# A change to a kernel

A Trainium2 kernel in raw Bass. Each change is traced through the code before it is run; then its result is given, and at the end why.

## The inputs

From the reference program:

~~~python
D_MODEL = 1024
BATCH = 1
SEQ = 512
DEPTH = 2
HEAD_DIM = 64
A_GROUPS = ((128, 1), (512, 4), (2048, 16))
A_HEADS_PER_GROUP = 4
A_N_GROUPS = len(A_GROUPS)
A_WIDTH = A_N_GROUPS * A_HEADS_PER_GROUP * HEAD_DIM
A_OUT = A_HEADS_PER_GROUP * HEAD_DIM
BLK = 128
B_CHUNK = 128
B_GROUPS = 4
B_WIDTH = 512
B_GROUP_DIM = B_WIDTH // B_GROUPS
C_WINDOWS = (2, 4, 8, 16)
C_GROUPS = len(C_WINDOWS)
C_WIDTH = 512
C_GROUP_DIM = C_WIDTH // C_GROUPS
N_BRANCH = 3
D_FF = 2816
EPS = 1e-6
Q_OFF = 0
K_OFF = Q_OFF + A_WIDTH
V_OFF = K_OFF + A_WIDTH
UB_OFF = V_OFF + A_WIDTH
VB_OFF = UB_OFF + B_WIDTH
C_OFF = VB_OFF + B_WIDTH
G_OFF = C_OFF + C_WIDTH
IN_WIDTH = G_OFF + N_BRANCH * D_MODEL
kernel_name = "hybrid_dilated_gmlp_pool_macaron"
_drawn_inputs = setup_inputs
def setup_inputs(seed: int = 0) -> dict:
    key = jax.random.key(seed)
    ks = jax.random.split(key, 32)
    f32 = jnp.float32
    nrm = lambda k, shape, fan_in: jax.random.normal(k, shape, f32) * (fan_in ** -0.5)
    gain = lambda k, shape: 1.0 + 0.05 * jax.random.normal(k, shape, f32)
    small = lambda k, shape: 0.01 * jax.random.normal(k, shape, f32)
    L = DEPTH
    return {
        "x": jax.random.normal(ks[0], (BATCH, SEQ, D_MODEL), f32),
        "ffn1_norm": gain(ks[1], (L, D_MODEL)),
        "ffn1_w_gate": nrm(ks[2], (L, D_MODEL, D_FF), D_MODEL),
        "ffn1_w_up": nrm(ks[3], (L, D_MODEL, D_FF), D_MODEL),
        "ffn1_w_down": nrm(ks[4], (L, D_FF, D_MODEL), D_FF),
        "mix_norm": gain(ks[5], (L, D_MODEL)),
        "w_in": nrm(ks[6], (L, D_MODEL, IN_WIDTH), D_MODEL),
        "b_gate": small(ks[7], (L, N_BRANCH * D_MODEL)),
        "b_ln_g": gain(ks[8], (L, B_WIDTH)),
        "b_ln_b": small(ks[9], (L, B_WIDTH)),
        "b_w_s": nrm(ks[10], (L, B_GROUPS, B_CHUNK, B_CHUNK), B_CHUNK),
        "b_b_s": gain(ks[11], (L, B_GROUPS, B_CHUNK)),
        "c_w": nrm(ks[12], (L, C_GROUPS, C_GROUP_DIM, C_GROUP_DIM), C_GROUP_DIM),
        "c_scale": gain(ks[13], (L, C_GROUPS, C_GROUP_DIM)),
        "w_proj_a": nrm(ks[14], (L, A_OUT, D_MODEL), A_OUT),
        "w_proj_b": nrm(ks[15], (L, B_WIDTH, D_MODEL), B_WIDTH),
        "w_proj_c": nrm(ks[16], (L, C_WIDTH, D_MODEL), C_WIDTH),
        "w_out": nrm(ks[17], (L, D_MODEL, D_MODEL), D_MODEL),
        "ffn2_norm": gain(ks[18], (L, D_MODEL)),
        "ffn2_w_gate": nrm(ks[19], (L, D_MODEL, D_FF), D_MODEL),
        "ffn2_w_up": nrm(ks[20], (L, D_MODEL, D_FF), D_MODEL),
        "ffn2_w_down": nrm(ks[21], (L, D_FF, D_MODEL), D_FF),
        "final_norm": gain(ks[22], (D_MODEL,)),
    }
def setup_inputs(seed=0):
    import zlib
    import numpy as np
    out = dict(_drawn_inputs(seed))
    spreads = {}
    factors = {'b_gate': 8.0,
     'b_ln_g': 4.196,
     'b_ln_b': 31.628,
     'b_b_s': 2.793,
     'c_scale': 2.969,
     'ffn2_norm': 3.483}
    for name, (base, spread) in spreads.items():
        noise = np.random.default_rng([zlib.crc32(name.encode()), seed]).standard_normal(out[name].shape)
        drawn = base * np.exp(spread * noise) if base else spread * noise
        out[name] = __import__('jax').numpy.asarray(drawn.astype(out[name].dtype))
    for name, factor in factors.items():
        out[name] = (out[name] * factor).astype(out[name].dtype)
    return out
~~~

## The kernel

This version passes the check below. Parts that the changes do not touch are left out, as marked.

~~~python
from contextlib import ExitStack, contextmanager
import concourse.bass as bass
from concourse import mybir
F32 = mybir.dt.float32
F32R = mybir.dt.float32r
BF16 = mybir.dt.bfloat16
I32 = mybir.dt.int32
ALU = mybir.AluOpType
ACT = mybir.ActivationFunctionType
P = 128
EPS = 1e-6
HEAD_DIM = 64
# ... lines 13 to 20 left out
UNIT_K = 8
UNIT_N = 256
class Count:
    def __init__(self, start=0):
        self.base, self.local, self.outer = start, 0, []
# ... lines 26 to 32 left out
        self.base, self.local = self.base + self.local + i * per, 0
    def leave(self, rounds, per):
        base, local = self.outer.pop()
        self.base, self.local = base, local + rounds * per
# ... lines 37 to 46 left out
def trunk(nc, x, ffn1_norm, ffn1_w_gate, ffn1_w_up, ffn1_w_down, mix_norm, w_in, b_gate, b_ln_g,
          b_ln_b, b_w_s, b_b_s, c_w, c_scale, w_proj_a, w_proj_b, w_proj_c, w_out, ffn2_norm,
          ffn2_w_gate, ffn2_w_up, ffn2_w_down, final_norm, out):
    DEPTH, D, FF = ffn1_w_gate.shape
    S = x.shape[1]
    KD = D // P
    KF = FF // P
    FF_UNITS = FF // UNIT_N
    D_PAIRS = D // UNIT_N
    TILES = S // P
    A_OUT = HEADS * HEAD_DIM
    A_WIDTH = GROUPS * A_OUT
    BW = b_ln_g.shape[1]
    KA, KB = A_OUT // P, BW // P
    Q_OFF, K_OFF, V_OFF = 0, A_WIDTH, 2 * A_WIDTH
    UB_OFF = 3 * A_WIDTH
    VB_OFF, C_OFF, G_OFF = UB_OFF + BW, UB_OFF + 2 * BW, UB_OFF + 3 * BW
    ATT = HEADS * RES
# ... lines 65 to 74 stand in the diff
    T1_, T3_, T2_, T4_, B11_, B21_, B22_ = (i * Q for i in range(7))
    A11_, A12_, A22_, S1_, S2_, S3_, S4_ = range(7)
    HI_ORDER = (A11_, A12_, A22_, S1_, S3_, S2_, S4_)
    assert (S, D, TILES, RES, KD) == (4 * P, 8 * P, 4, 4, 8) and len(DOWN_K) == 3
    assert FF % UNIT_N == 0 and D_PAIRS == 4 and BW == 2 * UNIT_N == S
    with ExitStack() as ctx:
        base = 16512
        def at(name, offset, cols, dt=F32):
            return nc.alloc_sbuf_tensor_at(name, [P, cols], dt, offset=base + offset)
        KB_ = 1024
# ... lines 85 to 87 left out
        raw = [at(f"raw{s}", (48 + 8 * s) * KB_, UNIT_K * UNIT_N) for s in range(2)]
        w_hi = [at(f"w_hi{s}", (64 + 16 * s) * KB_, UNIT_K * UNIT_N, F32R) for s in range(2)]
        w_lo = [at(f"w_lo{s}", (72 + 16 * s) * KB_, UNIT_K * UNIT_N, F32R) for s in range(2)]
# ... lines 91 to 93 left out
        gs, us = wide[:, S:3 * S], wide[:, 3 * S:5 * S]
# ... lines 95 to 99 left out
        M = 118 * KB_
        act_hi = at("act_hi", M, UNIT_K * S, F32R)
        act_lo = at("act_lo", M + 16 * KB_, UNIT_K * S, F32R)
# ... lines 103 to 105 left out
        raw7 = at("raw7", 16 * KB_, UNIT_K * UNIT_N)
        hi_d = at("hi_d", 32 * KB_, UNIT_K * UNIT_N, F32R)
        raw7_lo = at("raw7_lo", 16 * KB_, UNIT_K * UNIT_N, F32R)
        raw_lo = [at(f"raw_lo{s}", (48 + 8 * s) * KB_, UNIT_K * UNIT_N, F32R) for s in range(2)]
# ... lines 110 to 132 left out
        vT = [at("vT0", M + 20 * KB_, 2 * S), at("vT1", M + 36 * KB_, 2 * S), us]
# ... lines 134 to 192 left out
        side_evacuated = [sem(f"side_evacuated{s}") for s in range(2)]
# ... lines 194 to 203 left out
        act_hi_made = sem("act_hi_made")
        act_ready = sem("act_ready")
        w_sT_made = sem("w_sT_made")
# ... lines 207 to 237 left out
        s_ready = sem("s_ready")
# ... lines 239 to 241 left out
        TURNS_AT = (38, 76, 114, 152, 185, 217, 249, 281)
        MASK_STEPS = 1 + P // RES + (RES - 1) + 3 * RES
        OUT_DVE = ((0, 0, D // 2), (0, D // 2, D), (2, 0, D), (3, 0, D // 2))
        OUT_ACT = ((1, 0, D // 2), (1, D // 2, D), (3, D // 2, D))
        SUMS_AT = D - P
        OUT_BANKS = (0, 2, 0, 1)
        def index7(n):
            return n - PART_AT[1 if n < PART_AT[2] else 2]
        def buffers7(n, s0):
# ... lines 251 to 260 stand in the diff
            return t[:, at_col:at_col + Q].rearrange("p (k n) -> p k n", n=P)
        def pair(t, d, n=2 * S):
            return t[:, bass.ds(d * (2 * S), n)]
        @block.sync
        def _(sp):
            counts = dict(split_made=Count())
            def first_quarters():
                counts["split_made"].next()
                for q in range(D_PAIRS):
# ... lines 270 to 273 left out
            for vec in (ffn1_norm, final_norm, mix_norm, ffn2_norm, b_gate, c_scale):
                if len(vec.shape) == 1:
                    src = vec.rearrange("(k p) -> k p", p=P)
                elif len(vec.shape) == 2:
# ... lines 278 to 284 left out
            def load(parts):
                slot = load.slot
                sp.wait_ge(split_made, counts["split_made"].next())
                n = sum(src.shape[2] for src in parts)
                dst = raw[slot][:, 0:UNIT_K * n].rearrange("p (k n) -> p k n", n=n)
                for c, src in reversed(list(enumerate(parts))):
                    w = src.shape[2]
                    sp.dma_start(dst[:, 0:src.shape[1], c * w:(c + 1) * w], src).then_inc(raw_loaded[slot], 16)
                load.slot = 1 - slot
            load.slot = 0
# ... lines 295 to 297 left out
            def load7(src, i):
                dst = load7.dst[i % 3]
                sp.dma_start(dst[:, 0:src.shape[1] * UNIT_N].rearrange("p (k n) -> p k n", n=UNIT_N), src).then_inc(loaded7[i % 3], 16)
            def load_ffn(layer, w_gate, w_up, w_down, opened):
                s0 = 1 - load.slot if opened else load.slot
                g0 = counts["split_made"].now() - opened
                load7.dst = (raw7, raw[1 - s0], raw[s0])
                def split_of(n):
# ... lines 306 to 315 stand in the diff
                        if n < opened:
                            continue
                        src = view((w_gate, w_up)[j % 2], layer, (p0 + j // 2) * UNIT_N, UNIT_N)
                        if b == 0:
                            load([src])
                        else:
                            free7[n][0](free7[n][1])
                            load7(src, index7(n))
                            counts["split_made"].next()
                            load.slot = 1 - load.slot
                    k0, k1 = DOWN_K[b]
                    for d in range(D_PAIRS):
                        n = PART_AT[b] + 2 * (p1 - p0) + d
                        src = view(w_down, layer, d * UNIT_N, UNIT_N, k0, k1)
                        if b == 0:
                            load([src])
                            continue
                        free7[n][0](free7[n][1])
                        counts["split_made"].next()
# ... lines 335 to 341 stand in the diff
            load.slot = 1
            for layer in range(DEPTH):
                load_ffn(layer, ffn1_w_gate, ffn1_w_up, ffn1_w_down, 1)
                for off in (C_OFF, UB_OFF, VB_OFF):
                    for u in range(2):
                        load([view(w_in, layer, off + u * UNIT_N, UNIT_N)])
                for u in range(GROUPS):
                    load([view(w_in, layer, V_OFF + u * UNIT_N, UNIT_N)])
                for jp in range(2):
                    for a in QK_UNITS:
                        views = [view(w_in, layer, (Q_OFF if c < GROUPS else K_OFF) + (c % GROUPS) * A_OUT + jp * P, P)
                                 for c in a]
                        if jp == 0 and a == QK_UNITS[2]:
                            load(views[0:1])
                            load(views[1:2])
                        else:
                            load(views)
                def load_merge(col):
                    for g in range(3):
                        load([view(w_in, layer, G_OFF + g * D + col, UNIT_N)])
                    for w in (w_proj_b, w_proj_a, w_proj_c):
                        load([view(w, layer, col, UNIT_N)])
# ... lines 364 to 366 left out
                with rounds(sp, D_PAIRS // 2, counts, split_made=2) as half:
                    for d in range(2):
                        load([view(w_out, layer, half * (2 * UNIT_N) + d * UNIT_N, UNIT_N)])
                load_ffn(layer, ffn2_w_gate, ffn2_w_up, ffn2_w_down, 0)
                if layer < DEPTH - 1:
                    load([view(ffn1_w_gate, layer + 1, 0, UNIT_N)])
# ... lines 373 to 377 left out
        def _(pool):
# ... lines 379 to 399 left out
            for r in range(RES):
                m0 = masks[:, r * KEYS:r * KEYS + S]
                for sign, base_ in ((1, r), (-1, WINDOW0 - r)):
                    nc.gpsimd.affine_select(out=m0, in_=m0, compare_op=ALU.is_ge, fill=MASKED, base=base_,
                                            pattern=[[-sign, RES], [-RES * sign, P]],
                                            channel_multiplier=RES * sign).then_inc(mask_step, 1)
                    n += 1
                    pool.wait_ge(mask_step, n)
                m1 = masks[:, r * KEYS + S:r * KEYS + S + P]
                nc.gpsimd.affine_select(out=m1, in_=m1, compare_op=ALU.is_ge, fill=MASKED, base=0,
                                        pattern=[[-1, P]], channel_multiplier=1).then_inc(mask_step, 1)
                n += 1
            assert n == MASK_STEPS
            for layer in range(DEPTH):
                pool.wait_ge(side_evacuated[1], 4 + layer * 4 + (2 * layer + 1) * 7)
                nc.gpsimd.affine_select(out=w_sT[:, :], in_=w_sT[:, :], compare_op=ALU.is_ge, fill=0.0, base=0,
                                        pattern=[[0, KB], [1, CHUNK]], channel_multiplier=-1).then_inc(w_sT_made, 1)
        @block.tensor
        def _(pe):
            counts = {k: Count() for k in ("ev0", "ev1", "sv0", "sv1", "h", "acc", "act", "w_sT", "pooled",
                                           "vb", "p", "pT", "head", "y", "merged", "unit7", "s")}
            counts["unit"] = Count(2)
            pe_slot = [0]
            def begin(s):
                pe.wait_ge(evacuated[s], counts[f"ev{s}"].next())
                return psum[s]
            def begin_side(s):
                pe.wait_ge(side_evacuated[s], counts[f"sv{s}"].next())
                return side[s]
            def unit():
                pe.wait_ge(split_made, counts["unit"].next())
                slot = pe_slot[0]
                pe_slot[0] = 1 - slot
                return w_hi[slot], w_lo[slot]
            def columns(dst, w, x_hi, x_lo, ks, first, last, x_k0=0, need=None, pause=None, halves=False):
                whi, wlo = w
# ... lines 436 to 438 left out
                for at, (c, k) in enumerate(order):
# ... lines 440 to 445 left out
                    for n, (l, r) in enumerate(((whi, x_hi), (whi, x_lo), (wlo, x_hi))):
# ... lines 447 to 452 left out
            def one_column(o, w):
                whi, wlo = w
                for k in range(KD):
                    for n, (l, r) in enumerate(((whi, h_hi), (whi, h_lo), (wlo, h_hi))):
# ... lines 457 to 484 left out
            def unit7(n, s0):
                s = n % 2
                o, o2 = begin(s), begin_side(s)
                _, w_lo_, _, t, hi = buffers7(n, s0)
# ... lines 489 to 507 left out
            def ffn():
                s0 = 1 - pe_slot[0]
# ... lines 510 to 512 left out
                for n in range(2, 2 * PART_PAIRS[0][1]):
                    columns(begin(n % 2), unit(), h_hi, h_lo, range(KD), True, True).then_inc(unit_done, 1)
                for b, (p0, p1) in enumerate(PART_PAIRS):
                    if b == 1:
                        pe.wait_ge(s_ready, counts["s"].next())
                    if b > 0:
                        for n in range(PART_AT[b], PART_AT[b] + 2 * (p1 - p0)):
                            unit7(n, s0)
                    def need_act(k):
                        if k % 2 == 0:
                            pe.wait_ge(act_ready, counts["act"].next())
                    for d in range(D_PAIRS):
# ... lines 525 to 531 stand in the diff
            pe.wait_ge(consts_made, 3)
            def turn_in(d, o):
                pe.wait_ge(x_loaded[d], 16)
                for c in range(2):
                    for t in range(TILES):
                        a = d * (2 * S) + t * UNIT_N + c * P
                        mm = nc.tensor.transpose(o[:, c * S + t * P:c * S + (t + 1) * P], x_in[:, a:a + P], ident[:, :])
                mm.then_inc(turned, 1)
            turn_in(0, begin_side(0))
# ... lines 541 to 545 left out
            for q in range(D_PAIRS):
# ... lines 547 to 551 left out
                else:
                    whi, wlo = unit()
                for c in range(2):
                    for k in (2 * q, 2 * q + 1):
# ... lines 556 to 558 left out
                        for n, (l, r) in enumerate(((w_hi[0], h_hi), (w_hi[0], h_lo), (w_lo[0], h_hi))):
# ... lines 560 to 564 left out
            for layer in range(DEPTH):
# ... lines 566 to 589 left out
                def rows(s, n):
                    o = begin(s)
                    whi, wlo = unit()
                    for t in range(TILES):
                        d = o[:, t * UNIT_N:t * UNIT_N + n]
                        for k in range(KD):
                            b = slice(k * n, (k + 1) * n)
                            for m, (l, r) in enumerate(((h_hi, whi), (h_lo, whi), (h_hi, wlo))):
# ... lines 598 to 639 left out
                def project_to(end):
                    for q in range(stream["at"], end):
# ... lines 642 to 647 left out
                        whi, wlo = stream["w"]
                        l, r = ((whi, h_hi), (whi, h_lo), (wlo, h_hi))[n]
# ... lines 650 to 669 left out
                def turn_pair(n):
                    pe.wait_ge(p_made, counts["p"].next())
                    if n == 0:
                        pe.wait_ge(side_evacuated[1], counts["sv1"].now(1))
# ... lines 674 to 681 left out
                def value_pair(n):
                    jp, r = divmod(n, RES)
                    pe.wait_ge(pT_made, counts["pT"].next())
                    pe.wait_ge(side_evacuated[0], counts["sv0"].now(1 if n == PAIRS - 1 else 0))
# ... lines 686 to 743 left out
        def _(act):
# ... lines 745 to 747 left out
            slot = [0]
            def split(k=UNIT_K, n=UNIT_N, parts=1):
                s = slot[0]
                slot[0] = 1 - s
                act.wait_ge(raw_loaded[s], counts[f"raw{s}"].next(16 * parts))
                act.wait_ge(unit_done, counts["unit"].now(2))
                nc.scalar.activation(w_hi[s][:, 0:k * n], raw[s][:, 0:k * n], ACT.Copy).then_inc(hi_made, 1)
            def taken(s):
                if s < 2:
                    act.wait_ge(evacuated[s], counts[f"ev{s}"].next())
                else:
                    act.wait_ge(side_evacuated[s - 2], counts[f"se{s - 2}"].next())
            def input_hi(gain, d):
                for c in range(2):
                    a = bass.ds(d * (2 * S) + c * S, S)
                    mm = nc.scalar.activation(h_hi[:, a], xT[:, a], ACT.Copy,
                                              scale=table[:, bass.ds(gain + 2 * d + c, 1)])
                mm.then_inc(h_hi_made, 1)
            def square(d, sq):
                nc.scalar.activation(sq[:, :], pair(xT, d), ACT.Square).then_inc(sq_made, 1)
            def residual(gain, d, s):
                taken(s)
                square(d, us)
                input_hi(gain, d)
            def last_residual(d, s):
                if d == D_PAIRS - 1:
                    act.wait_ge(x_half, 1)
                    nc.scalar.activation(us[:, 0:S], xT[:, 2 * d * S:(2 * d + 1) * S], ACT.Square).then_inc(sq_made, 1)
                    taken(s)
                    nc.scalar.activation(us[:, S:2 * S], xT[:, (2 * d + 1) * S:(2 * d + 2) * S], ACT.Square).then_inc(sq_made, 1)
                else:
                    taken(s)
                    square(d, us)
            def root(cols=None):
                counts["sd0"].next()
                act.wait_ge(side_evacuated[0], counts["se0"].next())
# ... lines 784 to 786 left out
            def step(k=UNIT_K, n=UNIT_N, parts=1):
                split(k, n, parts)
                counts["unit"].next()
            widths = [k1 - k0 for k0, k1 in DOWN_K]
            def ffn(layer, gain, last):
                g0 = counts["unit"].now()
                s0 = 1 - slot[0] if last else slot[0]
                def sums_hi(made, which):
                    act.wait_ge(s_made, counts["s"].now(made))
                    for q in which:
                        a = slice(q * KH * HALF, (q + 1) * KH * HALF)
# ... lines 798 to 809 stand in the diff
                    act.wait_ge(evacuated[0], counts["ev0"].next())
                    silu()
# ... lines 812 to 826 stand in the diff
                    nc.scalar.activation(dst, src, ACT.Copy).then_inc(hi_made, 1)
                def hi_b1(n):
                    w_raw, w_lo_, t, t_lo, w = buffers7(n, s0)
                    i = index7(n) % 3
                    act.wait_ge(loaded7[i], counts[f"l{i}"].next(16))
                    hi(w[:, B11_:B11_ + 2 * Q].rearrange("p (h k n) -> p h k n", h=2, n=P), blocks(w_raw)[:, :, :, 0, :])
                def hi_t123(n):
                    w_raw, w_lo_, t, t_lo, w = buffers7(n, s0)
                    act.wait_ge(t_made, counts["t"].next())
                    hi(w[:, 0:3 * Q], t[:, 0:3 * Q])
                def hi_rest(n):
                    w_raw, w_lo_, t, t_lo, w = buffers7(n, s0)
                    act.wait_ge(t_made, counts["t"].next())
                    hi(w[:, T4_:T4_ + Q], t[:, T4_:T4_ + Q])
                    hi(tile7(w, B22_), blocks(w_raw)[:, 1, :, 1, :])
                def up_hi(i):
# ... lines 843 to 851 stand in the diff
                    else:
                        act.wait_ge(raw_loaded[r], counts[f"raw{r}"].next(16))
                    act.wait_ge(unit_done, counts["unit"].now(2))
                    a = slice(0, k * UNIT_N)
                    hi(w[:, a], (raw7 if d == 1 else raw[r])[:, a])
                for i in range(PART_PAIRS[0][1]):
                    inner(i)
                    inner_hi(i)
                for b, (p0, p1) in enumerate(PART_PAIRS):
                    n0, k = PART_AT[b], 2 * (p1 - p0)
                    if b > 0:
                        for n in range(n0, n0 + k):
                            m = counts["unit7"].now()
                            counts["unit7"].next()
                            if n == n0:
                                done(n - 1)
                                hi_b1(n + 1)
                                hi_t123(n + 1)
                            elif n % 2:
                                counts["ev0"].next()
# ... lines 872 to 878 stand in the diff
                                if n > n0:
# ... lines 880 to 898 stand in the diff
                            hi_rest(n0 + k + D_PAIRS)
                        elif not last or layer < DEPTH - 1:
                            split()
                        counts["unit"].next()
                        if not final:
                            counts[f"ev{d % 2}"].next()
                        elif last and layer == DEPTH - 1:
                            last_residual(d, d % 2)
# ... lines 907 to 909 left out
                if last:
                    if layer < DEPTH - 1:
                        split()
# ... lines 913 to 916 left out
            nc.scalar.activation(table[:, 0:GAINS], psum[0][:, 0:GAINS], ACT.Copy).then_inc(table_made, 1)
            act.wait_ge(table_made, 1)
            X_IN = (side[0], side[1], psum[1], side[0])
            def first_input(d, c):
                if c == 0:
                    act.wait_ge(turned, d + 1)
                nc.scalar.activation(h_hi[:, (2 * d + c) * S:(2 * d + c + 1) * S], X_IN[d][:, c * S:(c + 1) * S], ACT.Copy,
                                     scale=table[:, T_FFN1 + 2 * d + c:T_FFN1 + 2 * d + c + 1]).then_inc(first_h_hi, 1)
            def first_weights(q):
                a = slice(q * 2 * UNIT_N, (q + 1) * 2 * UNIT_N)
                act.wait_ge(first_loaded[q], 16)
                nc.scalar.activation(w_hi[0][:, a], raw[0][:, a], ACT.Copy).then_inc(first_hi, 1)
            def keep(d, taken_):
                act.wait_ge(first_h, 2 * d + 2)
                nc.scalar.activation(pair(xT, d), X_IN[d][:, :], ACT.Copy).then_inc(taken_, 1)
# ... lines 932 to 943 left out
            keep(1, side_evacuated[1])
            keep(2, evacuated[1])
            slot[0] = 1
            split()
            keep(3, side_evacuated[0])
# ... lines 949 to 952 left out
            nc.scalar.activation(table[:, GAINS:N_VEC], side[1][:, GAINS:N_VEC], ACT.Copy).then_inc(side_evacuated[1], 1)
            act.wait_ge(side_evacuated[1], counts["se1"].next())
            for layer in range(DEPTH):
# ... lines 956 to 967 left out
                nc.scalar.activation(w_sT[:, :], side[1][:, 0:KB * P], ACT.Copy).then_inc(side_evacuated[1], 1)
                step()
                counts["ev1"].next()
                def pool_hi(s):
# ... lines 972 to 974 left out
                    for c in range(2):
                        g = 2 * s + c
                        mm = nc.scalar.activation(yc_hi[:, g * S:(g + 1) * S], side[s][:, c * S:(c + 1) * S], ACT.Copy,
                                                  scale=table[:, bass.ds(T_CSCALE + layer * KB + g, 1)])
                    mm.then_inc(yc_hi_made, 1)
                for u in range(2):
                    step()
                    act.wait_ge(evacuated[u], counts[f"ev{u}"].next())
                    nc.scalar.activation(pair(ub, u), pair(ub, u), ACT.Gelu).then_inc(gelu_made, 1)
# ... lines 984 to 994 left out
                def gating_hi(s):
                    act.wait_ge(yb_made, counts["yb"].next())
                    nc.scalar.activation(pair(yb_hi, s), gs[:, :], ACT.Copy).then_inc(yb_hi_made, 1)
                act.wait_ge(ln_var_made, counts["ln"].next())
                nc.scalar.activation(ln_rs, ln_rs, ACT.Sqrt).then_inc(ln_std_made, 1)
                def take_values(u):
                    s = V_SIDES[u]
                    act.wait_ge(side_done[s], counts[f"sd{s}"].next())
                    nc.scalar.activation(
                        v[:, :].rearrange("p (r n) -> p r n", r=RES)[:, :, u * UNIT_N:(u + 1) * UNIT_N],
                        side[s][:, :].rearrange("p (r n) -> p r n", r=RES), ACT.Copy).then_inc(side_evacuated[s], 1)
# ... lines 1006 to 1027 left out
                def head_hi(n):
# ... lines 1029 to 1031 left out
                    nc.scalar.activation(dst, side[1][:, KEYS:KEYS + P], ACT.Copy).then_inc(ya_hi_made, 1)
# ... lines 1033 to 1042 left out
                def take_turned():
                    act.wait_ge(pT_written, counts["pT_written"].next())
                    nc.scalar.activation(pT[0][:, :], side[1][:, 0:KEYS], ACT.Copy).then_inc(pT_made, 1)
                    act.wait_ge(pT_written, counts["pT_written"].next())
                    nc.scalar.activation(pT[1][:, :], side[0][:, 0:KEYS], ACT.Copy).then_inc(side_evacuated[0], 1)
# ... lines 1048 to 1071 left out
                def project(d, col):
# ... lines 1073 to 1079 left out
                    nc.scalar.activation(pair(m_hi, d), gate[0][:, :], ACT.Copy).then_inc(merged_hi_made, 1)
                project(0, bias_col)
                with rounds(act, D_PAIRS - 1, counts, unit=6, raw0=48, raw1=48, ev0=3, ev1=3, merged=1) as i:
                    col = bias_col + i * 2 + 2
                    for g in range(3):
                        step(KB if g == 2 else UNIT_K)
# ... lines 1086 to 1095 left out
            for n, (t, c0, c1) in enumerate(OUT_ACT):
                act.wait_ge(turned, D_PAIRS + t + 1)
                nc.scalar.activation(x_out[:, t * D + c0:t * D + c1], (side + psum)[t][:, c0:c1], ACT.Copy,
# ... lines 1099 to 1102 left out
        def _(dve):
            counts = {k: Count() for k in ("unit", "hi", "step", "h_hi", "sq", "acc", "side0", "side1", "std", "rstd",
                                           "silu", "act_hi", "gelu", "ln_std", "yc_hi", "yb_hi", "exp",
# ... lines 1106 to 1108 left out
            slot = [0]
            def side_out(s, ins):
                ins.then_inc(side_evacuated[s], 1)
# ... lines 1112 to 1115 left out
            def split(k=UNIT_K, n=UNIT_N):
                s = slot[0]
                slot[0] = 1 - s
                dve.wait_ge(hi_made, counts["hi"].next())
                a = slice(0, k * n)
                nc.vector.tensor_tensor(w_lo[s][:, a], raw[s][:, a], w_hi[s][:, a].bitcast(F32),
                                        ALU.subtract).then_inc(split_made, 1)
            def step(k=UNIT_K, n=UNIT_N):
                split(k, n)
                done()
            def done():
# ... lines 1127 to 1135 left out
            def residual(scale, gain, d, s):
                take(scale, d, s)
                add_squares(us)
                input_lo(gain, d)
            def last_residual(scale, d, s):
                if d == D_PAIRS - 1:
                    for c in range(2):
                        if c == 0:
                            dve.wait_ge(last_half_done, DEPTH * 2 * D_PAIRS)
                        else:
                            done()
# ... lines 1147 to 1151 left out
                    for c in range(2):
                        dve.wait_ge(sq_made, counts["sq"].next())
                        dve.wait_ge(acc_ready, counts["acc"].now())
                        nc.vector.tensor_tensor(acc[:, :], acc[:, :], us[:, c * S:(c + 1) * S], ALU.add).then_inc(acc_ready, 1)
                        counts["acc"].next()
                else:
                    take(scale, d, s)
                    add_squares(us)
# ... lines 1160 to 1163 left out
            def take(scale, d, s):
                x_, src = pair(xT, d), (psum + side)[s][:, :]
# ... lines 1166 to 1172 left out
                else:
                    v_ = side_out(s - 2, i_)
                    dve.wait_ge(side_evacuated[s - 2], v_)
# ... lines 1176 to 1201 left out
            def ffn(layer, own, gain, last):
                g0 = counts["unit"].now()
                s0 = 1 - slot[0] if last else slot[0]
# ... lines 1205 to 1220 left out
                def sums_lo(which):
                    for q in which:
                        dve.wait_ge(s_hi_made, counts["s_hi"].next())
                        a = slice(q * KH * HALF, (q + 1) * KH * HALF)
                        i_ = nc.vector.tensor_tensor(s_lo[:, a], s_sum[:, a], s_hi[:, a].bitcast(F32), ALU.subtract)
                    return i_
                def while_up(i):
                    if i == 1:
                        normalise_input(range(KH))
# ... lines 1230 to 1237 stand in the diff
                        dve.wait_ge(s_made, layer * 6 + (3 if last else 0) + 1)
# ... lines 1239 to 1249 stand in the diff
                    if not (first and not last):
                        split()
                    if first:
                        split()
                        inverse_root(False)
# ... lines 1255 to 1261 stand in the diff
                    dve.wait_ge(evacuated[1], v_)
                    dve.wait_ge(silu_made, counts["silu"].next())
                    nc.vector.tensor_tensor(us[:, :], us[:, :], gs[:, :], ALU.mult).then_inc(act_made, 1)
                    act_lo_part(i)
                    behind_pair(i)
                def t_sums(n):
                    w_raw, w_lo_, t, t_lo, w = buffers7(n, s0)
                    i = index7(n) % 3
                    dve.wait_ge(loaded7[i], counts[f"l{i}"].next(16))
# ... lines 1271 to 1278 left out
                def lo_first(n):
                    w_raw, w_lo_, t, t_lo, w = buffers7(n, s0)
                    dve.wait_ge(hi_made, counts["hi"].next())
                    nc.vector.tensor_tensor(blocks(w_lo_)[:, :, :, 0, :], blocks(w_raw)[:, :, :, 0, :], w[:, B11_:B11_ + 2 * Q].bitcast(F32)
                                            .rearrange("p (h k n) -> p h k n", h=2, n=P), ALU.subtract).then_inc(part_made, 1)
                    dve.wait_ge(hi_made, counts["hi"].next())
                    nc.vector.tensor_tensor(t_lo[:, 0:3 * Q], t[:, 0:3 * Q], w[:, 0:3 * Q].bitcast(F32),
                                            ALU.subtract).then_inc(part_made, 1)
                def lo_rest(n):
                    w_raw, w_lo_, t, t_lo, w = buffers7(n, s0)
                    dve.wait_ge(hi_made, counts["hi"].next())
                    nc.vector.tensor_tensor(t_lo[:, T4_:T4_ + Q], t[:, T4_:T4_ + Q], w[:, T4_:T4_ + Q].bitcast(F32),
# ... lines 1291 to 1298 stand in the diff
                    nc.vector.tensor_tensor(lo[:, a], (raw7 if d == 1 else raw[r])[:, a], w[:, a].bitcast(F32),
                                            ALU.subtract).then_inc(split_made, 1)
                    if d == 1:
                        counts["l0"].next(16)
                def two_halves(t):
                    return t.rearrange("p (h t) -> p h t", h=2)
                def twice(t):
                    return t.unsqueeze(1).broadcast_to([P, 2, HALF])
                def unit7(b, n, n0, k, pending):
                    s = n % 2
                    m = counts["unit7"].now()
                    counts["unit7"].next()
                    dst = us if s else gs
# ... lines 1312 to 1318 stand in the diff
                                                  two_halves(psum[s][:, 0:S]), twice(p1_copy), ALU.add))
                    if n < n0 + k - 1:
                        lo_rest(n + 1)
                    dve.wait_ge(product_done, 6 * m + 5)
                    chain(nc.vector.tensor_tensor(two_halves(u34[:, :]), two_halves(psum[s][:, S:2 * S]), twice(u2), ALU.add))
                    evac(s, nc.vector.tensor_tensor(dst[:, 3 * HALF:], psum[s][:, 3 * HALF:], u34[:, 0:HALF], ALU.add))
                    if pending is not None:
                        act_lo_part(pending)
                    if n < n0 + k - 2:
                        t_sums(n + 2)
                    done()
                    v_ = side_out(s, nc.vector.tensor_tensor(dst[:, HALF:3 * HALF], side[s][:, 0:S], u34[:, :], ALU.add))
                    if s == 1:
                        dve.wait_ge(side_evacuated[1], v_)
                        dve.wait_ge(silu_made, counts["silu"].next())
                        nc.vector.tensor_tensor(us[:, :], us[:, :], gs[:, :], ALU.mult).then_inc(act_made, 1)
                for i in range(PART_PAIRS[0][1]):
                    inner(i)
                for b, (p0, p1) in enumerate(PART_PAIRS):
                    n0, k = PART_AT[b], 2 * (p1 - p0)
                    if b > 0:
# ... lines 1340 to 1363 stand in the diff
                            done()
                        if not final:
                            take(0.5, d, d % 2)
                        elif last and layer == DEPTH - 1:
                            last_residual(0.5, d, d % 2)
                        else:
                            residual(0.5, gain, d, d % 2)
                if last:
                    if layer < DEPTH - 1:
                        split()
            handed = 100
            for s_, n in ((evacuated[0], 1), (evacuated[1], 1), (side_evacuated[0], 1), (side_evacuated[1], 1),
                          (split_made, 2), (unit_done, 2), (head_made, 1)):
                for _ in range(n):
# ... lines 1378 to 1388 left out
            def first_weights(q):
                a = slice(q * 2 * UNIT_N, (q + 1) * 2 * UNIT_N)
                dve.wait_ge(first_hi, q + 1)
                nc.vector.tensor_tensor(w_lo[0][:, a], raw[0][:, a], w_hi[0][:, a].bitcast(F32),
# ... lines 1393 to 1396 left out
            side_out(0, nc.vector.tensor_copy(pair(xT, 0), side[0][:, :]))
# ... lines 1398 to 1409 left out
            slot[0] = 1
            split()
# ... lines 1412 to 1420 left out
            for layer in range(DEPTH):
# ... lines 1422 to 1444 left out
                for u in range(2):
                    if u == 0:
                        split()
# ... lines 1448 to 1452 left out
                    done()
# ... lines 1454 to 1457 left out
                    split()
                    pool_sums(2 * u + 1)
                for u in range(2):
                    if u == 1:
                        split()
                    done()
                    evac(u, scaled(two(pair(ub, u)), u))
# ... lines 1465 to 1469 left out
                for u in range(2):
                    split()
# ... lines 1472 to 1490 left out
                split()
# ... lines 1492 to 1496 left out
                def gating(s):
# ... lines 1498 to 1505 left out
                    dve.wait_ge(side_evacuated[s], v_)
                    nc.vector.tensor_tensor(gs[:, :], gs[:, :], pair(ub, s), ALU.mult).then_inc(yb_made, 1)
                    dve.wait_ge(yb_hi_made, counts["yb_hi"].next())
                    nc.vector.tensor_tensor(pair(yb_lo, s), gs[:, :], pair(yb_hi, s).bitcast(F32),
# ... lines 1510 to 1518 left out
                for u in range(GROUPS):
                    if u > 0:
                        split()
# ... lines 1522 to 1527 left out
                    done()
# ... lines 1529 to 1561 left out
                def score_max(n):
# ... lines 1563 to 1565 left out
                    dve.wait_ge(side_evacuated[0], v_)
# ... lines 1567 to 1581 left out
                def take_half(h):
# ... lines 1583 to 1585 left out
                    else:
                        done()
# ... lines 1588 to 1592 left out
                for n in range(PAIRS):
# ... lines 1594 to 1598 left out
                    if n < 4:
                        take_half((0, 2, 3, 5)[n])
                        split()
                        if n in (0, 2):
                            take_half((1, None, 4)[n])
                    elif n in (4, 7):
                        take_half(6 if n == 4 else 10)
                        take_half(7 if n == 4 else 11)
                    elif n == 5:
                        split()
                        take_half(8)
                    else:
                        take_half(9)
                        split(KB)
                head_lo(PAIRS - 1)
                def project(d):
# ... lines 1615 to 1619 left out
                    split()
                    dve.wait_ge(evacuated[0], v_)
                    chain(nc.vector.tensor_tensor(gate[0][:, :], gate[0][:, :], gate[1][:, :], ALU.add))
                    done()
# ... lines 1624 to 1628 left out
                    nc.vector.tensor_tensor(pair(m_lo, d), gate[0][:, :], pair(m_hi, d).bitcast(F32),
                                            ALU.subtract).then_inc(merged_ready, 1)
                project(0)
                with rounds(dve, D_PAIRS - 1, counts, unit=6, hi=6, ev0=3, ev1=3, step=1, gate=3, merged=1) as i:
                    for g in range(3):
                        step(KB if g == 2 else UNIT_K)
# ... lines 1635 to 1671 left out
~~~

## The check

Each version is built for the chip and then run in the instruction-level simulator with its race detector on. The run must end, and the outputs must be finite and agree with the reference within bounds. A version can fail by a data race, a semaphore race, a deadlock, NaN or inf, wrong values, a read of memory that it has not written, or a refusal by the build. The simulator fills memory that was never written with NaN and refuses most reads of bytes that still belong to an earlier tile.

## Change 1, to the kernel above

~~~diff
--- before.py
+++ after.py
@@ -65,10 +65,9 @@
     PAIRS = ATT // 2
     KEYS = S + 2 * P
     QK_UNITS = ((0, 1), (2, 3), (4, 5))
-    DOWN_K = [(k, min(k + UNIT_K, KF)) for k in range(0, KF, UNIT_K)]
-    PART_PAIRS = ((0, 4), (4, 8), (8, 11))
-    PART_AT = (0, 12, 24)
-    FF_ALL = 34
+    PART_PAIRS = ((0, 3), (3, 7), (7, 11))
+    PART_AT = (0, 10, 22)
+    DOWN_K = [(2 * p0, 2 * p1) for p0, p1 in PART_PAIRS]
     HALF = x.shape[1] // 2
     KH = KD // 2
     Q = KH * P
@@ -251,10 +250,8 @@
             i = index7(n)
             return ((raw7, raw[1 - s0], raw[s0])[i % 3], (raw7_lo, raw_lo[1 - s0], raw_lo[s0])[i % 3],
                     t7_sum[s0][i % 3], t7_lo[s0][i % 3], (hi7_0, hi7_1[s0])[i % 2])
-        def home_d(b, d, w):
-            if d > 0:
-                return w, w_hi[w], w_lo[w]
-            return (w, hi_d, w_lo[w]) if b == 1 else (1 - w, hi_d, w_hi[w])
+        def home_d(d, w):
+            return w, w_hi[w] if d else hi_d, w_lo[w]
         def blocks(t):
             return t[:, :].rearrange("p (h k c n) -> p h k c n", h=2, k=KH, c=2)
         def tile7(t, at_col):
@@ -306,10 +303,11 @@
                     sp.wait_ge(split_made, g0 + n + 3)
                 def done(n):
                     sp.wait_ge(unit_done, g0 + n + 3)
-                free7 = {12: (done, 7), 13: (split_of, 11), 14: (split_of, 10), 15: (done, 12), 16: (done, 13), 17: (done, 14),
-                         18: (done, 15), 19: (done, 16), 20: (done, 17), 21: (done, 18), 22: (split_of, 20), 23: (done, 19),
-                         24: (split_of, 21), 25: (split_of, 23), 26: (split_of, 22), 27: (done, 24), 28: (done, 25),
-                         29: (done, 26), 30: (done, 28), 31: (done, 27), 32: (done, 29), 33: (split_of, 30)}
+                free7 = {10: (done, 5), 11: (split_of, 9), 12: (split_of, 8), 13: (done, 10), 14: (done, 11), 15: (done, 12),
+                         16: (done, 13), 17: (done, 14), 18: (done, 15), 19: (done, 16), 20: (split_of, 18), 21: (done, 17),
+                         22: (split_of, 19), 23: (split_of, 21), 24: (split_of, 20), 25: (done, 22), 26: (done, 23),
+                         27: (done, 24), 28: (done, 25), 29: (done, 26), 30: (done, 27), 31: (done, 28), 32: (split_of, 30),
+                         33: (done, 29)}
                 for b, (p0, p1) in enumerate(PART_PAIRS):
                     for j in range(2 * (p1 - p0)):
                         n = PART_AT[b] + j
@@ -335,7 +333,7 @@
                         if d == 1:
                             load7(src, 0)
                         else:
-                            r = home_d(b, d, load.slot)[0]
+                            r = home_d(d, load.slot)[0]
                             dst = raw[r][:, 0:(k1 - k0) * UNIT_N].rearrange("p (k n) -> p k n", n=UNIT_N)
                             sp.dma_start(dst, src).then_inc(raw_loaded[r], 16)
                         load.slot = 1 - load.slot
@@ -525,7 +523,7 @@
                         o = begin(d % 2)
                         whi, wlo = unit()
                         if d == 0 and b > 0:
-                            whi, wlo = home_d(b, d, s0)[1:]
+                            whi, wlo = home_d(d, s0)[1:]
                         ks = range(2 * (p1 - p0))
                         columns(o, (whi, wlo), act_hi, act_lo, ks, True, True, need=need_act if d == 0 else None,
                                 halves=b == len(PART_PAIRS) - 1).then_inc(unit_done, 1)
@@ -798,12 +796,12 @@
                         nc.scalar.activation(s_hi[:, a], s_sum[:, a], ACT.Copy).then_inc(s_hi_made, 1)
                 def silu():
                     nc.scalar.activation(gs[:, :], gs[:, :], ACT.Silu).then_inc(silu_made, 1)
-                def inner(i, k_next=UNIT_K):
+                def inner(i):
                     first = i == 0
                     if not (first and not last):
                         split()
                     counts["unit"].next()
-                    split(k_next)
+                    split(UNIT_K if i < PART_PAIRS[0][1] - 1 else DOWN_K[0][1])
                     counts["unit"].next()
                     if first:
                         root()
@@ -812,15 +810,11 @@
                     counts["ev1"].next()
                     if i == 2:
                         sums_hi(1, HI_ORDER[0:2])
-                    elif i == 3:
-                        sums_hi(3, HI_ORDER[4:6])
                 def inner_hi(i):
                     act.wait_ge(act_made, counts["act"].next())
-                    nc.scalar.activation(pair(act_hi, i % 4), us[:, :], ACT.Copy).then_inc(act_hi_made, 1)
+                    nc.scalar.activation(pair(act_hi, i), us[:, :], ACT.Copy).then_inc(act_hi_made, 1)
                     if i == 2:
                         sums_hi(2, HI_ORDER[2:4])
-                    elif i == 3:
-                        sums_hi(3, HI_ORDER[6:7])
                 def done(n):
                     act.wait_ge(unit_done, g0 + n + 3)
                 def hi(dst, src):
@@ -843,9 +837,9 @@
                     counts["ev1"].next()
                     counts["se1"].next()
                     act.wait_ge(act_made, counts["act"].next())
-                    nc.scalar.activation(pair(act_hi, i % 4), us[:, :], ACT.Copy).then_inc(act_hi_made, 1)
-                def split_d(b, k, d):
-                    r, w, _ = home_d(b, d, slot[0])
+                    nc.scalar.activation(pair(act_hi, i), us[:, :], ACT.Copy).then_inc(act_hi_made, 1)
+                def split_d(k, d):
+                    r, w, _ = home_d(d, slot[0])
                     slot[0] = 1 - slot[0]
                     if d == 1:
                         act.wait_ge(loaded7[0], counts["l0"].next(16))
@@ -872,7 +866,7 @@
                                 act.wait_ge(side_evacuated[0], counts["se0"].next())
                                 silu()
                             else:
-                                up_hi(p0 + (n - n0) // 2 - 1)
+                                up_hi((n - n0) // 2 - 1)
                             act.wait_ge(product_done, 6 * m + 1)
                             nc.scalar.activation(p1_copy, side[n % 2][:, S:S + HALF], ACT.Copy).then_inc(p1_copied, 1)
                             if n < n0 + k - 1:
@@ -880,19 +874,21 @@
                                     done(n - 1)
                                 hi_rest(n + 1)
                             else:
-                                split_d(b, k, 0)
+                                split_d(k, 0)
                             if n < n0 + k - 2:
                                 act.wait_ge(product_done, 6 * m + 2)
                                 hi_b1(n + 2)
                                 act.wait_ge(product_done, 6 * m + 5)
                                 hi_t123(n + 2)
                             counts["unit"].next()
-                        up_hi(p1 - 1)
+                        up_hi(p1 - p0 - 1)
                     final = b == len(PART_PAIRS) - 1
                     for d in range(D_PAIRS):
                         end = d == D_PAIRS - 1
                         if not end:
-                            split_d(b, k, d + 1) if b > 0 else split()
+                            split_d(k, d + 1) if b > 0 else split(k)
+                            if b == 0 and d < 2:
+                                sums_hi(3, HI_ORDER[4:6] if d == 0 else HI_ORDER[6:7])
                         elif not final:
                             hi_b1(n0 + k + D_PAIRS)
                             hi_t123(n0 + k + D_PAIRS)
@@ -1230,8 +1226,6 @@
                     elif i == 2:
                         sums_a()
                         nc.vector.memset(small[:, 126:127], 0.0).then_inc(s_made, 1)
-                    elif i == 3:
-                        sums_lo(HI_ORDER[0:2])
                 def behind_pair(i):
                     if i == 1:
                         normalise_input(range(KH, KD)).then_inc(s_made, 1)
@@ -1239,11 +1233,10 @@
                     elif i == 2:
                         sums_b().then_inc(s_made, 1)
                         dve.wait_ge(s_made, layer * 6 + (3 if last else 0) + 3)
-                    elif i == 3:
-                        sums_lo(HI_ORDER[2:4])
+                        sums_lo(HI_ORDER[0:1])
                 def act_lo_part(i):
                     dve.wait_ge(act_hi_made, counts["act_hi"].next())
-                    nc.vector.tensor_tensor(pair(act_lo, i % 4), us[:, :], pair(act_hi, i % 4).bitcast(F32),
+                    nc.vector.tensor_tensor(pair(act_lo, i), us[:, :], pair(act_hi, i).bitcast(F32),
                                             ALU.subtract).then_inc(act_ready, 1)
                 def inner(i):
                     first = i == 0
@@ -1255,7 +1248,7 @@
                     done()
                     evac(0, scaled(two(gs[:, :]), 0))
                     if not first:
-                        split()
+                        split(UNIT_K if i < PART_PAIRS[0][1] - 1 else DOWN_K[0][1])
                     while_up(i)
                     done()
                     v_ = evac(1, scaled(two(us[:, :]), 1))
@@ -1291,8 +1284,8 @@
                                             ALU.subtract).then_inc(part_made, 1)
                     dve.wait_ge(hi_made, counts["hi"].next())
                     nc.vector.tensor_tensor(blocks(w_lo_)[:, 1, :, 1, :], blocks(w_raw)[:, 1, :, 1, :], tile7(w, B22_).bitcast(F32), ALU.subtract).then_inc(split_made, 1)
-                def split_d(b, k, d):
-                    r, w, lo = home_d(b, d, slot[0])
+                def split_d(k, d):
+                    r, w, lo = home_d(d, slot[0])
                     slot[0] = 1 - slot[0]
                     dve.wait_ge(hi_made, counts["hi"].next())
                     a = slice(0, k * UNIT_N)
@@ -1312,7 +1305,7 @@
                     if n < n0 + k - 1:
                         lo_first(n + 1)
                     else:
-                        split_d(b, k, 0)
+                        split_d(k, 0)
                     dve.wait_ge(product_done, 6 * m + 3)
                     dve.wait_ge(p1_copied, m + 1)
                     chain(nc.vector.tensor_tensor(wide[:, :].rearrange("p (q t) -> p q t", t=HALF)[:, 0:3 + 4 * s:2 + 4 * s, :],
@@ -1340,24 +1333,24 @@
                         pending = None
                         for n in range(n0, n0 + k):
                             unit7(b, n, n0, k, pending)
-                            pending = p0 + (n - n0) // 2 if n % 2 else None
-                        act_lo_part(p1 - 1)
+                            pending = (n - n0) // 2 if n % 2 else None
+                        act_lo_part(p1 - p0 - 1)
                     final = b == len(PART_PAIRS) - 1
                     if final:
                         clear_acc()
                     for d in range(D_PAIRS):
                         end = d == D_PAIRS - 1
                         if not end:
-                            split_d(b, k, d + 1) if b > 0 else split()
+                            split_d(k, d + 1) if b > 0 else split(k)
                         elif not final:
                             lo_first(n0 + k + D_PAIRS)
                             lo_rest(n0 + k + D_PAIRS)
                         elif not last or layer < DEPTH - 1:
                             split()
-                        if b == 0 and d == 0:
-                            sums_lo(HI_ORDER[4:6])
-                        elif b == 0 and d == 1:
-                            sums_lo(HI_ORDER[6:7]).then_inc(s_ready, 1)
+                        if b == 0 and d < 2:
+                            sums_lo(HI_ORDER[1 + 2 * d:3 + 2 * d])
+                        elif b == 0 and d == 2:
+                            sums_lo(HI_ORDER[5:7]).then_inc(s_ready, 1)
                         if not final and d >= 2:
                             t_sums(n0 + k + d + 2)
                         if not (final and end and last and layer == DEPTH - 1):
~~~

### Trace

1. The hunks, in order.
- Constants: PART_PAIRS becomes (0,3),(3,7),(7,11), PART_AT (0,10,22), DOWN_K (0,6),(6,14),(14,22). FF_ALL goes.
- `home_d` loses `b` and its third-part case; it chooses raw, w_hi/hi_d and w_lo.
- SP: the `free7` table is renumbered; the down load uses the new `home_d`.
- PE: the new `home_d`.
- ACT: `inner` sizes its second split itself. `sums_hi` for i==3 moves to down units d=0,1. act_hi pairs are indexed relative to the part; `split_d` drops b; b=0 down splits use k.
- DVE: the `sums_lo` calls are regrouped as 1+2+2+2, with s_ready at d=2. act_lo pairs, `split_d` and `split(k)` change as on ACT.

2. Unit totals. Part 0 is 6+4=10 units, part 1 is 8+4=12 (10..21), part 2 is 8+4=12 (22..33). The total is 34, so PART_AT agrees, and the base semaphores unit_done and split_made still advance 34 per ffn. Each part has even length, so slot parity relative to s0 is kept.

3. Does free7 follow? Old part 1 was 12:(done,7), 13:(split_of,11), 14:(split_of,10), 15:(done,12) and so on to 23:(done,19). Subtracting 2 gives 10:(done,5), 11:(split_of,9), 12:(split_of,8), 13:(done,10), up to 21:(done,17). New part 2 opens 22:(split_of,19), 23:(split_of,21), 24:(split_of,20), which is old 24..26 less 2. Its tail 28:(done,25), 30:(done,27), 31:(done,28), 32:(split_of,30), 33:(done,29) is part 1's tail plus 12. The table is consistent with `home_d(d, w)` giving part 2 the layout part 1 had.

4. Widths at the end of part 0. The splits run ahead: inner(0) reaches unit 2, inner(1) units 3 and 4, inner(2) units 5 and 6. Unit 6 is the first down unit, loaded with six k blocks. At i=2, `split(UNIT_K if i < PART_PAIRS[0][1] - 1 else DOWN_K[0][1])` splits 6 blocks on both engines. Units 7, 8, 9 use `split(k)` with k=6. PE uses `ks = range(2 * (p1 - p0))`, six blocks. No stale block is read.

5. Could the regrouped sums deadlock? DVE's behind_pair(2) needs one s_hi_made; ACT's inner(2) supplies two on s_made 1, which behind_pair(1) gave. DVE d=0 needs three in all: ACT inner_hi(2) brings four, after act_made of pair 2 and s_made 2, both earlier on DVE. DVE d=1 needs five: ACT d=0 brings six. DVE d=2 needs seven: ACT d=1 brings seven. No cycle arises, all seven blocks are made, and the s_ready increment follows the last. The placement of s_sum, s_hi and s_lo is left out, so aliasing there stays unexamined.

6. Activation pairs: part 0 writes pairs 0..2, parts 1 and 2 write 0..3. `need_act` waits 3, 4 and 4 times; act_lo_part increments 3, 4 and 4 times. In part 1, `up_hi((n - n0) // 2 - 1)` at n0+2 gives 0, and the last call gives 3. These agree with DVE's pending values 0,1,2 and then 3.

7. What else counts the recursive units? `unit7` runs once per up or gate unit of parts 1 and 2. Before: 8+6=14 per ffn. After: 8+8=16. Each `unit7` does `v_ = side_out(s, ...)` with s = n % 2, which increments side_evacuated[s]. So side_evacuated[1] gets 7 per ffn before and 8 after. The waits through Count objects move with the loops, and `product_done, 6 * m + ...` uses m from the same loop. Absolute constants need a look.

8. One such constant stands on Pool: `pool.wait_ge(side_evacuated[1], 4 + layer * 4 + (2 * layer + 1) * 7)`. Its 7 is the old count per ffn; (2*layer+1) is the number of ffns before this mixer. The diff does not touch it.

9. Values for layer 0; the wait asks for 11. Increments to side_evacuated[1] before the ffn: one from the `handed` loop, one from `keep(1, side_evacuated[1])`, one from the table copy `table[:, GAINS:N_VEC] ... then_inc(side_evacuated[1], 1)`. That is 3. The old ffn1 added 7, making 10, and the ACT copy `nc.scalar.activation(w_sT[:, :], side[1][:, 0:KB * P], ACT.Copy).then_inc(side_evacuated[1], 1)` made 11. That confirms the constant: the wait meant exactly that copy. Now ffn1 adds 8, so 3+8=11 is reached at the evacuation of unit n=29, the last odd unit of part 2.

10. Is Pool held by anything else? The printed loop has only this wait before `affine_select(out=w_sT, in_=w_sT, ...)`. The mask steps end long before. So Pool reads and writes w_sT while PE is still in the last down units of ffn1, before ACT's copy. ACT's printed copy comes later, and nothing printed makes ACT wait for w_sT_made before it. Pool's in-place read/write and ACT's write of w_sT are unordered. As the Trainium skill's architecture overview states, engines run in parallel and only semaphores order them.

11. Layer 1: the wait is 8+21=29, while three ffns now give 24 instead of 21, so it is met three increments early. The same fault repeats.

12. How it shows: Pool's early select touches w_sT before ACT fills it, and the ACT copy then overwrites the masked result. The unordered pair is certain on every schedule. If w_sT's bytes were never written earlier, a read of unwritten memory is also possible; the address of w_sT is left out. Were neither caught, the causal mask on w_s would be lost and values would be wrong. The semaphore's increments themselves are not shown to be unordered, so a semaphore race is less likely.

13. Remaining places: the halves branch for part 2 now has 8 blocks; its body is left out, though `ks` feeds it. The last_half_done total DEPTH*2*D_PAIRS does not depend on part sizes as printed.

14. Weighing: the renumbering and sums close, but the stale 7 on Pool does not. The forecast is a data race on w_sT between Pool's affine_select and ACT's copy in layer 0, with an unwritten read as the second possibility.

Verdict before the run: it fails with a data race (chance of passing: 3 in 100).

### Result

The version failed with a data race.

~~~text
RaceCondition: Single-core race (core 0)
WRITE(w_sT_104) without proper synchronization with prior op READ(act_lo_67) which is PE instruction #2008, but this WRITE is only synchronized with PE instructions through #2003.
Prior Instruction I-2974 :  PE Matmult out=[dt.float32@psum0_set:[[1024, 128], [1, 512]]] in=[dt.float32r@act_lo_67_set+512:[[4096, 128], [1, 512]], dt.float32r@hi_d_72_set+256:[[2048, 128], [1, 128]]] start_tensor_calc=False stop_tensor_calc=False tile_size=(128, 128) tile_position=(0, 0) 
Current Instruction I-801 :  PL TensorScalarAffineSelect wait:S[side_evacuated1]>=11 out=[dt.float32@w_sT_104_set:[[512, 128], [1, 512]]] in=[R[Pool_zero], dt.float32@w_sT_104_set:[[512, 128], [1, 512]]] base=0 pattern=[[0, 4], [1, 128]] channel_multiplier=-1 compare_op=AluOpType.is_ge fill_value=nan  update:S[w_sT_made]++1
~~~

## Trying a fix

Steps 8 to 10 found it: Pool's `S[side_evacuated1]>=11` is met before ACT's copy. The message shows another victim: PE's #2008 still reads `act_lo_67`, whose bytes `w_sT_104` evidently shares, while the wait covers only #2003. Each ffn's 7 must become 8.

~~~diff
--- before.py
+++ after.py
@@ -410,5 +410,5 @@
             assert n == MASK_STEPS
             for layer in range(DEPTH):
-                pool.wait_ge(side_evacuated[1], 4 + layer * 4 + (2 * layer + 1) * 7)
+                pool.wait_ge(side_evacuated[1], 4 + layer * 4 + (2 * layer + 1) * 8)
                 nc.gpsimd.affine_select(out=w_sT[:, :], in_=w_sT[:, :], compare_op=ALU.is_ge, fill=0.0, base=0,
                                         pattern=[[0, KB], [1, CHUNK]], channel_multiplier=-1).then_inc(w_sT_made, 1)
~~~

The waits become 12 and 32. In layer 0, 3 + 8 + 1 = 12 is ACT's copy; layer 1 adds 4 mixer increments and two more ffns of 8. That copy follows the PE writes it evacuates, so Pool also comes after the down units. No increment or buffer is added. The remaining risk is a fault the early stop hid: the end of part 2 with eight blocks, the handover to the mixer, or left-out aliases. Chance of passing: 86 in 100.

The patched version passed the check.

The run confirms that a factor of 8 removes the race and that no further fault shows in the simulator; the patched version was not run on a chip. The patch cures the fault and gives up nothing of the change: Pool again waits for ACT's copy. The forecast that this copy follows the PE writes it evacuates rests on left-out lines of ACT and PE.

## Why change 1 failed

A wait for at least a literal count guards a buffer only while the count cannot be reached before the intended increment. The Trainium skill's architecture overview says that engines run in parallel and are ordered only by semaphores. Before the change, 3 + 7 + 1 made ACT's copy that increment; after it, 3 + 8 reaches 11 at unit 29, before the down units of part 2. On a chip Pool could overwrite `act_lo` under the matmul, and ACT's later copy would erase the mask (not run).

The trace in hindsight. The forecast of a data race was right. Steps 7 to 9 decided it, and their counts hold. Step 9's label for unit 29 is wrong, though: it is the last odd `unit7` unit of part 2, whose down units 31 and 33 are odd too. The reported pair was another one: steps 12 and 14 expected Pool against "ACT's copy", while the message names Pool's write against PE's read of `act_lo`. The overlap of the two buffers could not be seen, because the address of `w_sT` is left out, as step 12 said; step 5 named only `s_sum`, `s_hi` and `s_lo`. Step 12's possible unwritten read is not excluded by the `act_lo` bytes being in use: the simulator also refuses most reads of bytes that still belong to an earlier tile. Step 10's claim that nothing holds ACT for `w_sT_made` rested on printed lines only and stays untested. Step 11's early wait in layer 1, 29 where 32 is needed, was not reached in the failing run; the patched version mends it with the same factor.

To carry over. When a change alters how many increments a semaphore gets per pass, search every engine for waits with literal counts on that semaphore and recompute which increment now meets each one, Pool's included. A wait met too early can also expose buffers that share bytes with the one it guards.
